# A change to a kernel

A Trainium2 kernel in raw Bass. Each change is traced through the code before it is run; then its result is given, and at the end why.

## The inputs

From the reference program:

~~~python
D_MODEL = 1024
BATCH = 1
SEQ = 256
DEPTH = 2
N_MIXERS = 3
BLOCK = 128
RMS_EPS = 1e-6
SWA_HEADS = 16
SWA_KV_HEADS = 2
SWA_HEAD_DIM = 64
SWA_WINDOW = 128
REL_BUCKETS = 32
REL_MAX_DIST = 128
SB_HEADS = 16
SB_HEAD_DIM = 64
MLA_HEADS = 16
MLA_NOPE_DIM = 64
MLA_ROPE_DIM = 32
MLA_V_DIM = 64
MLA_Q_RANK = 384
MLA_KV_RANK = 256
ROPE_THETA = 10000.0
FFN_DIM = 2816
N_EXPERTS = 8
TOP_K = 2
EXPERT_DIM = 3584
kernel_name = 'hybrid_swa_stickbreak_mla_moe_trunk'
_drawn_inputs = setup_inputs
def setup_inputs(seed: int = 0) -> dict:
    key = jax.random.key(seed)
    ks = jax.random.split(key, 24)
    f32 = jnp.float32
    nA, nB, nC = _n_layers_of(0), _n_layers_of(1), _n_layers_of(2)
    n_dense, n_moe = len(range(0, DEPTH, 2)), len(range(1, DEPTH, 2))
    def w(k, shape, fan_in):
        return jax.random.normal(k, shape, f32) * (fan_in ** -0.5)
    def gain(k, shape):
        return 1.0 + 0.02 * jax.random.normal(k, shape, f32)
    qkv_a = (SWA_HEADS + 2 * SWA_KV_HEADS) * SWA_HEAD_DIM
    mla_down = MLA_Q_RANK + MLA_KV_RANK + MLA_ROPE_DIM
    return {
        'x': jax.random.normal(ks[0], (BATCH, SEQ, D_MODEL), f32),
        'rel_bias': 0.5 * jax.random.normal(ks[1], (REL_BUCKETS, SWA_HEADS), f32),
        'attn_norm': gain(ks[2], (DEPTH, D_MODEL)),
        'ffn_norm': gain(ks[3], (DEPTH, D_MODEL)),
        'final_norm': gain(ks[4], (D_MODEL,)),
        'swa_w_qkv': w(ks[5], (nA, D_MODEL, qkv_a), D_MODEL),
        'swa_b_qkv': 0.02 * jax.random.normal(ks[6], (nA, qkv_a), f32),
        'swa_sinks': 0.5 * jax.random.normal(ks[7], (nA, SWA_HEADS), f32),
        'swa_w_o': w(ks[8], (nA, SWA_HEADS * SWA_HEAD_DIM, D_MODEL), SWA_HEADS * SWA_HEAD_DIM),
        'sb_w_qkv': w(ks[9], (nB, D_MODEL, 3 * SB_HEADS * SB_HEAD_DIM), D_MODEL),
        'sb_w_o': w(ks[10], (nB, SB_HEADS * SB_HEAD_DIM, D_MODEL), SB_HEADS * SB_HEAD_DIM),
        'mla_w_down': w(ks[11], (nC, D_MODEL, mla_down), D_MODEL),
        'mla_q_norm': gain(ks[12], (nC, MLA_Q_RANK)),
        'mla_w_uq': w(ks[13], (nC, MLA_Q_RANK, MLA_HEADS * (MLA_NOPE_DIM + MLA_ROPE_DIM)), MLA_Q_RANK),
        'mla_kv_norm': gain(ks[14], (nC, MLA_KV_RANK)),
        'mla_w_ukv': w(ks[15], (nC, MLA_KV_RANK, MLA_HEADS * (MLA_NOPE_DIM + MLA_V_DIM)), MLA_KV_RANK),
        'mla_w_o': w(ks[16], (nC, MLA_HEADS * MLA_V_DIM, D_MODEL), MLA_HEADS * MLA_V_DIM),
        'ffn_w_gate': w(ks[17], (n_dense, D_MODEL, FFN_DIM), D_MODEL),
        'ffn_w_up': w(ks[18], (n_dense, D_MODEL, FFN_DIM), D_MODEL),
        'ffn_w_down': w(ks[19], (n_dense, FFN_DIM, D_MODEL), FFN_DIM),
        'moe_router': w(ks[20], (n_moe, D_MODEL, N_EXPERTS), D_MODEL),
        'moe_w_gate': w(ks[21], (n_moe, N_EXPERTS, D_MODEL, EXPERT_DIM), D_MODEL),
        'moe_w_up': w(ks[22], (n_moe, N_EXPERTS, D_MODEL, EXPERT_DIM), D_MODEL),
        'moe_w_down': w(ks[23], (n_moe, N_EXPERTS, EXPERT_DIM, D_MODEL), EXPERT_DIM),
    }
def setup_inputs(seed=0):
    import zlib
    import numpy as np
    out = dict(_drawn_inputs(seed))
    spreads = {}
    factors = {'final_norm': 2.872, 'swa_sinks': 5.349}
    for name, (base, spread) in spreads.items():
        noise = np.random.default_rng([zlib.crc32(name.encode()), seed]).standard_normal(out[name].shape)
        drawn = base * np.exp(spread * noise) if base else spread * noise
        out[name] = __import__('jax').numpy.asarray(drawn.astype(out[name].dtype))
    for name, factor in factors.items():
        out[name] = (out[name] * factor).astype(out[name].dtype)
    return out
~~~

## The kernel

This version passes the check below. Parts that the changes do not touch are left out, as marked.

~~~python
from contextlib import ExitStack
import numpy as np
import concourse.bass as bass
from concourse import mybir
F32 = mybir.dt.float32
F32R = mybir.dt.float32r
I32 = mybir.dt.int32
U32 = mybir.dt.uint32
ALU = mybir.AluOpType
ACT = mybir.ActivationFunctionType
AX = mybir.AxisListType
P = 128
SEQ, D = 256, 1024
TB = SEQ // P
DT = D // P
HALF = 512
DH = D // HALF
# ... lines 18 to 21 left out
GROUP = 4
# ... lines 23 to 27 left out
QUAD = 32
GROUPS = P // QUAD
CHUNKS = 3
CAP = CHUNKS * QUAD
# ... lines 32 to 34 left out
SPAN_TILES = SPAN // P
OUT = D // GROUPS
SLOTS = 8
SLOT = EDIM
# ... lines 39 to 52 left out
HALF_T = DT // 2
# ... lines 54 to 63 left out
        kind, b = name[1:]
        return kind != "down" and b < FFN_BLOCKS - 1 and (kind, b) != ("gate", 0)
    return name in (("q1", 1), ("k1", 0), ("k1", 1))
def unit_ends():
    ends, at = [], {}
    def add(name, *keys):
# ... lines 70 to 74 left out
    for kind, b in block_order(FFN_BLOCKS):
# ... lines 76 to 113 left out
    for tb in range(TB):
# ... lines 115 to 132 left out
        self.at, self.fills, self.frees, self.next = {}, [0] * 8, [0] * 8, 0
    def use(self, key, bank=None, counted=True):
        if bank is None:
            bank = self.next
            self.next = (bank + 1) % 8
        self.at[key] = (bank, self.fills[bank], self.frees[bank])
        self.fills[bank] += 1
        self.frees[bank] += counted
LAST = H // GROUP - 1
def plan():
# ... lines 143 to 171 left out
    for tb, bank in enumerate((4, 5)):
        u.use(("wo0", 0, tb), bank)
    u.use(("oT0", 1), 6)
    for tb, bank in enumerate((2, 7)):
# ... lines 176 to 186 left out
        for kind in ("gate", "up"):
# ... lines 188 to 194 left out
    for tb in range(TB):
# ... lines 196 to 211 left out
        for tb in range(TB):
# ... lines 213 to 215 left out
    for dh in range(DH):
        for tb in range(TB):
            u.use(("wo1", dh, tb), (4, 5, 0, 1)[2 * dh + tb])
    transposed("xT", (2, 3, 6, 7))
    u.use("quad logits", 4)
    u.use("logits", 5)
    u.use("places", 0)
    u.use(("first gather", 0), 1)
    u.use(("first gather", 1), 5)
    u.use("first slots", 7)
    fills, frees = list(u.fills), list(u.frees)
    for kind in ("g", "u"):
        for b in range(2 * CHUNKS):
            u.use((kind, b), b)
        if kind == "g":
# ... lines 231 to 243 stand in the diff
    def __init__(self, engine, sem):
        self.engine, self.sem, self.n, self.i, self.each = engine, sem, 0, None, 0
    def mark(self, instruction):
        instruction.then_inc(self.sem, 1)
        self.n += 1
    def settle(self):
        self.engine.wait_ge(self.sem, self.n if self.i is None else self.i * self.each + self.n)
# ... lines 251 to 256 left out
def build(nc, a):
    ctx = ExitStack()
    with ctx:
        def sb(name, shape, dt=F32):
            return ctx.enter_context(nc.sbuf_tensor(name, shape, dt))
        def sem(name):
            return ctx.enter_context(nc.semaphore(name))
        unit_size = HALF_T * HALF
        raw_area = sb("raw_area", [P, RAW * unit_size])
        x = sb("x", [P, TB, D])
        h = sb("h", [P, TB, D])
        qT = sb("qT", [P, FT, SEQ])
        kv_area = sb("kv_area", [P, 4096])
# ... lines 270 to 277 left out
        gain_row = sb("gain_row", [P, D])
# ... lines 279 to 287 left out
        sumsq = sb("sumsq", [P, TB, DH])
# ... lines 289 to 300 left out
        picks = sb("picks", [P, 12, TB])
        crowd = sb("crowd", [P, 8])
        posm = sb("posm", [P, TB, E])
        comb = sb("comb", [P, TB, E])
        pcol = sb("pcol", [P, TB, 1])
        top = sb("top", [P, TB, E])
# ... lines 307 to 317 stand in the diff
        with nc.sbuf_tensor("split_area", [P, split_size + input_size + 6 * HALF], F32R) as split_area:
            pass
        late_area = sb("late_area", [P, split_size + input_size + 6 * HALF])
        def place_of(area, n):
            return area[:, n * unit_size:(n + 1) * unit_size].rearrange("p (t n) -> p t n", t=HALF_T)
# ... lines 323 to 325 left out
        inT = split_area[:, split_size:split_size + input_size].rearrange("p (a t s) -> p a t s", a=2, t=DT)
# ... lines 327 to 329 left out
        slots = [area[:, n * SLOT:(n + 1) * SLOT] for area in (raw_area, late_area) for n in range(SLOTS // 2)]
        first_rows = gain_row[0:2 * DT, HALF + SEQ:HALF + SEQ + P]
        minus_ones = early_area[:, 0:P]
        other_rows = early_area[0:OTHERS, P:2 * P]
        router = early_area[:, :].rearrange("p (t e) -> p t e", t=DT)
        ident = ident_tile[:, :]
        tri = consts[:, C_TRI:C_TRI + P]
        before = consts[:, C_BEFORE:C_BEFORE + P]
# ... lines 338 to 341 left out
        bias_mask = kv_area[:, :].rearrange("p (h k) -> p h k", h=H)
# ... lines 343 to 345 left out
        gains = [c for n in range(2) for c in (first_columns[:, n * DT:(n + 1) * DT],
                                               columns[:, QKV_TILES + n * DT:QKV_TILES + (n + 1) * DT])]
# ... lines 348 to 357 left out
        kT = kv_area[:, 0:2048].rearrange("p (t s) -> p t s", t=FT)
        v_sb = kv_area[:, 2048:4096].rearrange("p (t s) -> p t s", t=TB)
# ... lines 360 to 372 left out
        act_up = work[:, 0:CHUNKS * SPAN].rearrange("p (c f) -> p c f", c=CHUNKS)
        w0 = CHUNKS * SPAN
        place = work[:, w0:w0 + TB * CAP].rearrange("p (t s) -> p t s", t=TB)
        w0 += TB * CAP
        x_gained = [work[:, w0 + n * HALF:w0 + (n + 1) * HALF] for n in range(TB)]
        w0 = (SLOTS // 2) * SLOT
        gathered = late_area[:, w0:w0 + DT * CAP].rearrange("p (t s) -> p t s", t=DT)
# ... lines 380 to 400 stand in the diff
        high_done = sem("high_done")
        low_done = sem("low_done")
        units_used = sem("units_used")
        minus_sinks_ready = sem("minus_sinks_ready")
        first_biases_ready = sem("first_biases_ready")
# ... lines 406 to 436 left out
        h_ready = sem("h_ready")
# ... lines 438 to 457 left out
        h_stored = sem("h_stored")
        weights_ready = sem("weights_ready")
        rows_gathered = sem("rows_gathered")
        slots_ready = sem("slots_ready")
        pool_steps = sem("pool_steps")
# ... lines 463 to 468 left out
        def begin(pe, key, i=None):
            b, _, n = USES[key]
            if looped(key):
                pe.wait_ge(psum_free[b], i * FREES[b] + n)
            elif n > 0:
                pe.wait_ge(psum_free[b], n)
            return bank[:, b, :]
        def filled(ins, key):
            ins.then_inc(psum_full[USES[key][0]], 1)
        def full(eng, key, i=None):
            b, n, _ = USES[key]
            eng.wait_ge(psum_full[b], i * FILLS[b] + (n + 1) if looped(key) else n + 1)
            return bank[:, b, :]
        def freed(ins, key):
            ins.then_inc(psum_free[USES[key][0]], 1)
        def taken(eng, key, i=None):
            b, _, n = USES[key]
            eng.wait_ge(psum_free[b], i * FREES[b] + (n + 1) if looped(key) else n + 1)
# ... lines 487 to 498 left out
        for kind in ("gate", "up"):
            for n in range(2):
                narrow[AT[("ffn", kind, FFN_BLOCKS - 1)] + n] = FFN - (FFN_BLOCKS - 1) * HALF
        def make_high(act, n):
# ... lines 503 to 507 left out
            nc.scalar.copy(high[n % SPLIT][:, :, 0:c], raw[r][:, :, 0:c]).then_inc(high_done, 1)
        def make_high_halves(act, n):
            r, c = n % RAW, narrow.get(n, HALF)
            act.wait_ge(raw_full[r], 16)
            for part, signal in ((0, half_high), (1, high_done)):
                tiles = slice(part * HALF_T // 2, (part + 1) * HALF_T // 2)
                nc.scalar.copy(high[n % SPLIT][:, tiles, 0:c], raw[r][:, tiles, 0:c]).then_inc(signal, 1)
        def make_low_halves(dve, n, halves):
            r, c = n % RAW, narrow.get(n, HALF)
            for part, made, signal in ((0, half_high, half_low), (1, high_done, low_done)):
                dve.wait_ge(made, halves if part == 0 else n + 1)
# ... lines 519 to 551 left out
        def _(sp):
            for tb in range(TB):
                sp.dma_start(x[:, tb, :], a["x"][0, tb * P:(tb + 1) * P, :]).then_inc(x_loaded[tb], 16)
            def load(n, dst, src):
                if n >= RAW:
                    sp.wait_ge(low_done, n - RAW + 1)
                sp.dma_start(dst, src).then_inc(raw_full[n % RAW], 16)
            def row_half(n, w, k, c0, c1):
                r0 = k * HALF_T * P
# ... lines 561 to 570 left out
            def quarters(n, w, c0):
                for k in range(2):
                    for dh in range(DH):
                        m, r0, lo = n + DH * k + dh, k * HALF_T * P, c0 + dh * HALF
                        load(m, raw[m % RAW][:, :, :],
                             w[r0:r0 + HALF_T * P, lo:lo + HALF].rearrange("(t p) n -> p t n", p=P))
            def rows(n, w, r0, r1):
# ... lines 578 to 583 left out
            sp.dma_start(consts[:, P:C_COLS], a["consts"][:, P:C_COLS]).then_inc(consts_loaded, 16)
            deep_half(AT["q0"] + 2, w, HALF)
            sp.wait_ge(rows_stored, 16)
            sp.dma_start(hankel,
                         bass.AP(bias_dram, 1, [[1, P], [2 * WINDOW, H], [1, WINDOW]])).then_inc(hankel_loaded, 16)
            deep_half(AT["q0"] + 3, w, HALF + SEQ)
            quarters(AT["wo0"], a["swa_w_o"][0], 0)
            for kind, b in block_order(FFN_BLOCKS):
# ... lines 592 to 594 left out
                else:
                    (rows if kind == "down" else columns)(AT[("ffn", kind, b)], a["ffn_w_" + kind][0], lo, hi)
# ... lines 597 to 599 left out
            quarters(AT["v1"], a["sb_w_qkv"][0], 2 * D)
            quarters(AT["wo1"], a["sb_w_o"][0], 0)
            def slot_clear(m):
                if m < SLOTS // 2:
                    last = -(-(m + 1) * SLOT // unit_size)
                    sp.wait_ge(low_done, N_MOE - RAW + last)
                else:
                    full(sp, ("wo1", 0 if m == SLOTS // 2 else DH - 1, TB - 1))
            def expert_loads(e, i):
                for m in range(LOADS):
                    if m >= SLOTS:
                        load_used(sp, m - SLOTS, 0 if i is None else i)
                    elif i is None:
                        slot_clear(m)
                    else:
                        load_used(sp, m - SLOTS + LOADS, i - 1)
# ... lines 616 to 623 stand in the diff
                    w = a["moe_w_down"][0][bass.ds(e, 1), r0:r0 + SPAN, :].rearrange("o f d -> (o f) d")
                    middle = SPAN_TILES // 2 * P
                    half = w[middle:middle + P, part * HALF:(part + 1) * HALF]
                    tiles = w[0:middle, :] if part == 0 else w[middle + P:SPAN, :]
                    if part == 1:
                        sp.dma_start(slot[:, 0:HALF], half).then_inc(arrived, 16)
                    c0 = part * HALF
                    sp.dma_start(slot[:, c0:c0 + middle * D // P].rearrange("p (t n) -> p t n", n=D),
                                 tiles.rearrange("(t p) n -> p t n", p=P)).then_inc(arrived, 16)
                    if part == 0:
                        sp.dma_start(slot[:, SLOT - HALF:SLOT], half).then_inc(arrived, 16)
            expert_loads(0, None)
            with sp.Fori(1, E) as i:
                expert_loads(i, i)
            sp.wait_ge(items_ready, 1)
            items = sp.value_load(n_items[0:1, 0:1], min_val=E, max_val=PASSES * E)
            with sp.If(items > E):
                with sp.Fori(E, items, E) as before_pass:
                    with sp.Fori(0, E) as e:
                        expert_loads(e, before_pass + e)
            sp.wait_ge(summed, (items - 1) * SUMS + SUM_STARTS)
            for tb in range(TB):
                sp.dma_start(x[:, tb, :], sum_rows(tb * P, (tb + 1) * P)).then_inc(x_back, 16)
            for tb in range(TB):
                for dh in range(DH):
                    if dh == 0:
                        sp.wait_ge(h_ready, TB * DH * (len(NORMS) - 1 - LATE) + tb + 1)
                    else:
                        sp.wait_ge(half_scaled, tb + 1)
                    cols = slice(dh * HALF, (dh + 1) * HALF)
                    sp.dma_start(a["out"][0, tb * P:(tb + 1) * P, cols], h[:, tb, cols]).then_inc(stored, 16)
            sp.wait_ge(stored, 16 * TB * DH)
        @block.gpsimd
        def _(pool):
# ... lines 658 to 663 left out
            taken(pool, "bias rows")
# ... lines 665 to 672 left out
            for n in range(2):
                heads = slice(n * H // 2, (n + 1) * H // 2)
# ... lines 675 to 680 left out
            taken(pool, "columns")
# ... lines 682 to 686 left out
            nc.gpsimd.tensor_tensor(router[:, :, 0:E], router[:, :, 0:E],
                                    gains[3].unsqueeze(2).to_broadcast([P, DT, E]), ALU.mult).then_inc(router_ready, 1)
            for n in range(FT):
                pool.wait_ge(fail_ready, n + 1)
                if n >= 2:
                    for half in range(2):
                        full(pool, ("z", n - 2, half))
# ... lines 694 to 711 stand in the diff
                pool.wait_ge(summed, i * SUMS + SUM_STARTS)
                for c in range(CHUNKS):
                    if c != 1:
                        taken(pool, ("y", c // 2), i)
                    pool.sem_inc(pool_steps, 1)
                    pool.indirect_dma_start(out=sum_dram[:, :],
                                            out_offset=bass.IndirectOffsetOnAxis(slot_row[c][:, 0:1], 0),
                                            in_=y_sb[:, c, :], in_offset=None, compute_op=ALU.add).then_inc(summed, 16)
            rows_for_next(items - 1)
            pool.wait_ge(gain_loaded, 16 * (len(NORMS) - LATE))
            pool.wait_ge(x_added, DH)
            nc.gpsimd.tensor_tensor(x_gained[0], x[:, 0, HALF:D], gain_row[:, HALF:D], ALU.mult).then_inc(half_gained[0], 1)
        @block.scalar
        def _(act):
            def load_gain(k):
                name, layer = NORMS[k]
                row = a[name].rearrange("(o d) -> o d", o=1) if layer is None else a[name][layer:layer + 1]
                if k > LATE:
                    act.wait_ge(h_ready, TB * DH * (k - LATE))
                act.dma_start(gain_row[:, :], row.to_broadcast([P, D])).then_inc(gain_loaded, 16)
# ... lines 732 to 734 left out
            steps = Steps(act, act_steps)
            def added(name):
                return lambda tb, dh: taken(act, (name, dh, tb))
# ... lines 738 to 783 left out
            def input_part_high(name, j):
                b = full(act, (name, j))
                nc.scalar.copy(inT_high[:, 2 * j:2 * j + 2, :].rearrange("p t s -> p (t s)"), b).then_inc(input_high_ready, 1)
# ... lines 787 to 858 left out
            def ffn_high(b):
# ... lines 860 to 868 left out
                nc.scalar.copy(hidden(b)[0], f_prod[:, 0:cols]).then_inc(f_high_ready, 1)
# ... lines 870 to 929 left out
            def routed_part(j):
                b = full(act, ("xT", j))
                freed(nc.scalar.copy(routed[:, 2 * j:2 * j + 2, :].rearrange("p t s -> p (t s)"), b), ("xT", j))
            norm(3, added("wo1"), lambda: (routed_part(1), routed_part(3)))
            nc.scalar.preload_act_table(ACT.Exp)
            load_gain(4)
# ... lines 936 to 955 stand in the diff
                item(i)
            k = len(NORMS) - 1
            nc.scalar.preload_act_table(ACT.Sqrt)
            for n in range(TB * DH):
                act.wait_ge(x_added, n + 1)
                squares(n // DH, n % DH)
            act.wait_ge(total_sq_ready, TB * (k + 1))
            nc.scalar.activation(root[:, :], total_sq[:, :], ACT.Sqrt, scale=1.0 / D, bias=eps[:, :]).then_inc(root_ready, TB)
            act.wait_ge(rstd_ready, 1)
            for tb in range(TB):
                act.wait_ge(half_gained[tb], 1)
                nc.scalar.mul(h[:, tb, HALF:D], x_gained[tb], rstd[:, k, tb:tb + 1]).then_inc(half_scaled, 1)
        @block.vector
        def _(dve):
            V = nc.vector
            steps = Steps(dve, dve_steps)
# ... lines 972 to 976 left out
            def add_to_x(key, tb, dh, i=None, scale=None):
                b = full(dve, key, i)
                part = x[:, tb, dh * HALF:(dh + 1) * HALF]
                if scale is None:
                    ins = V.tensor_tensor(part, part, b, ALU.add)
                else:
                    ins = V.scalar_tensor_tensor(part, b, scale, part, ALU.mult, ALU.add)
                freed(ins, key)
# ... lines 985 to 988 left out
            def norm(k, name=None, unit=None):
                def sum_of_halves(tb, sums):
                    dve.wait_ge(sumsq_ready, sums)
                    V.tensor_tensor(total_sq[:, tb:tb + 1], sumsq[:, tb, 0:1], sumsq[:, tb, 1:2],
                                    ALU.add).then_inc(total_sq_ready, 1)
# ... lines 994 to 999 left out
                def scaled(tb, halves=range(DH)):
                    for dh in halves:
                        cols = slice(dh * HALF, (dh + 1) * HALF)
                        V.scalar_tensor_tensor(h[:, tb, cols], x[:, tb, cols], rstd[:, k, tb:tb + 1], gain_row[:, cols],
                                               ALU.mult, ALU.mult).then_inc(h_ready, 1)
# ... lines 1005 to 1028 left out
            def input_part_low(name, j):
                inputs[0] += 1
                dve.wait_ge(input_high_ready, inputs[0])
                part = slice(2 * j, 2 * j + 2)
# ... lines 1033 to 1043 left out
            def row_scales(k, unit=None):
                dve.wait_ge(sumsq_ready, TB * DH * (k + 1))
                V.tensor_tensor(total_sq[:, :], sumsq[:, :, 0], sumsq[:, :, 1], ALU.add).then_inc(total_sq_ready, TB)
# ... lines 1047 to 1051 left out
                V.tensor_tensor(diagonal, ident.unsqueeze(1).to_broadcast([P, TB, P]),
                                rstd[:, k, :].unsqueeze(2).to_broadcast([P, TB, P]), ALU.mult).then_inc(diagonal_ready, 1)
# ... lines 1054 to 1059 left out
            def late_norm(k, name, unit, early, scales=(None, None)):
                def add(dh, tb):
# ... lines 1062 to 1104 left out
            V.tensor_scalar(minus_sinks[:, :].rearrange("p (g f j) -> p g f j", g=H // GROUP, f=2),
                            sinks[:, :].rearrange("p (g j f) -> p g f j", g=H // GROUP, f=2),
                            -1.0, None, ALU.mult).then_inc(minus_sinks_ready, 1)
            spread_scales(0)
            b = full(dve, "columns")
            V.tensor_scalar(first_biases[:, :], b[:, 0:2], SCALE, None, ALU.mult).then_inc(first_biases_ready, 1)
# ... lines 1111 to 1121 left out
            def biased(g):
# ... lines 1123 to 1125 left out
                for kind, c0, c1 in (("s1", 0, 2 * P), ("s0", 2 * P, 3 * P)):
                    for half in range(2):
                        first = GROUP * g + half
# ... lines 1129 to 1156 left out
            V.tensor_tensor(qT[:, 0:2, :], b.rearrange("p (t s) -> p t s", t=2), by_token(spread),
                            ALU.mult).then_inc(first_queries_ready, 1)
# ... lines 1159 to 1199 left out
            for kind, b in block_order(FFN_BLOCKS):
                if whole_depth(("ffn", kind, b)):
                    for c in range(2):
                        cols = slice(c * HALF, (c + 1) * HALF)
                        n = AT[("ffn", kind, b)] + c
                        if kind == "gate":
                            halves_added(("fg", b, c), n, f_gate[:, cols])
                            gate = f_gate[:, cols].rearrange("p (t s) -> p t s", t=2)
                            V.tensor_tensor(gate, gate, by_token(spread), ALU.mult).then_inc(gate_scaled, 1)
                        else:
# ... lines 1210 to 1213 left out
                            V.tensor_tensor(f_prod[:, cols], f_silu[:, cols], f_up[:, cols], ALU.mult).then_inc(prod_ready, 1)
# ... lines 1215 to 1236 left out
                elif kind == "down" and b < FFN_BLOCKS - 2:
                    ffn_low(b + 1)
                    if b == 1:
                        V.tensor_scalar(mask_scale[:, :], ident, -MASKED, None, ALU.mult).then_inc(masks_ready, 1)
# ... lines 1241 to 1244 left out
            for j in range(FT // 2):
                if j >= 2:
                    sums = head_sums[j % 2]
                    halves_added(("q1", j), AT["q1"] + j, sums)
                    V.scalar_tensor_tensor(qT[:, 2 * j:2 * j + 2, :], sums.rearrange("p (t s) -> p t s", t=2), SCALE,
                                           by_token(spread), ALU.mult, ALU.mult).then_inc(heads_ready, 1)
# ... lines 1251 to 1257 left out
            def keys_scaled(j):
                V.tensor_tensor(kT[:, 2 * j:2 * j + 2, :], head_sums[j % 2].rearrange("p (t s) -> p t s", t=2),
                                by_token(spread), ALU.mult).then_inc(heads_ready, 1)
# ... lines 1261 to 1311 left out
            def link(ins):
                steps.mark(ins)
                steps.settle()
# ... lines 1315 to 1326 left out
            freed(V.tensor_tensor(logits, b[:, 0:TB * E].rearrange("p (t e) -> p t e", t=TB), wide(rstd[:, 3, :]), ALU.mult),
                  "logits")
            taken(dve, "logits")
            for tb in range(TB):
                ins = V.max(top[:, tb, :], logits[:, tb, :])
            link(ins)
            for tb in range(TB):
                ins = V.max_index(top_at[:, tb, :], top[:, tb, :], logits[:, tb, :])
            link(ins)
            link(V.tensor_copy(R[2], top_at[:, :, :]))
# ... lines 1337 to 1340 left out
            link(ins)
            V.tensor_tensor(R[6], R[1], R[4], ALU.add).then_inc(picks_ready, 1)
            last_scaled[1]()
            b = full(dve, "places")
            link(V.scalar_tensor_tensor(posm[:, :, :], b[:, 0:TB * E].rearrange("p (t e) -> p t e", t=TB), 1.0, R[6],
                                        ALU.add, ALU.mult))
            for tb in range(TB):
                ins = V.tensor_scalar(place[:, tb, :], iota[:, 1:CAP + 1], posm[:, tb, 0:1], None, ALU.is_equal)
            ins.then_inc(place_ready, 1)
            last_scaled[2]()
            def choose(e):
                steps.mark(V.tensor_copy(pcol[:, :, :], posm[:, :, e]))
                steps.settle()
                for tb in range(TB):
                    ins = V.tensor_scalar(place[:, tb, :], iota[:, 1:CAP + 1], pcol[:, tb, :], None, ALU.is_equal)
# ... lines 1356 to 1370 stand in the diff
                link(V.tensor_tensor(slot_spare[:, :], slot_spare[:, :], slot_rows, ALU.add))
                for c in range(CHUNKS):
                    V.tensor_copy(slot_row[c][:, :], slot_spare[:, c:c + 1]).then_inc(slots_ready, 1)
                here = posm[:, :, bass.ds(i & (E - 1), 1)]
                steps.mark(V.tensor_scalar(here, here, -float(CAP), None, ALU.add))
# ... lines 1376 to 1383 stand in the diff
                    weight = slot_sum[:, b // 2, 1:2]
                    freed(V.scalar_tensor_tensor(swiglu_part(b), p[:, 0:PART], weight, swiglu_part(b), ALU.mult, ALU.mult),
                          ("u", b))
# ... lines 1387 to 1393 stand in the diff
                for c in range(CHUNKS):
                    ins = V.tensor_scalar(place_back[:, c, :], iota, slot_token[:, c:c + 1], None, ALU.is_equal)
                ins.then_inc(place_back_ready, 1)
                dve.wait_ge(x_back, 16 * TB)
                for tb in range(TB):
                    dve.wait_ge(scattered, tb + 1)
                    for dh in range(DH):
                        first = tb * GROUPS + 2 * dh
                        part = x[:, tb, dh * HALF:(dh + 1) * HALF].rearrange("p (q n) -> p q n", q=2)
                        V.tensor_tensor(part, part, bank[:, first:first + 2, 0:OUT], ALU.add).then_inc(x_added, 1)
            ins = V.tensor_reduce(crowd[:, 0:1], b[:, TB * E:(TB + 1) * E], axis=AX.X, op=ALU.max)
            freed(ins, "places")
            taken(dve, "places")
            for n in range(1, PASSES):
                V.tensor_scalar(crowd[:, n:n + 1], crowd[:, 0:1], float(n * CAP), float(E), ALU.is_gt, ALU.mult)
            link(V.memset(crowd[:, PASSES:PASSES + 1], float(E)))
            link(V.tensor_reduce(crowd[:, PASSES + 1:PASSES + 2], crowd[:, 1:PASSES + 1], axis=AX.X, op=ALU.add))
            V.tensor_copy(n_items[:, :], crowd[:, PASSES + 1:PASSES + 2]).then_inc(items_ready, 1)
            dve.wait_ge(gap_exp, 1)
            link(V.tensor_scalar(K[6], K[5], 1.0, None, ALU.add))
            link(V.reciprocal(K[7], K[6]))
            link(V.tensor_tensor(K[8], K[5], K[7], ALU.mult))
            link(V.tensor_tensor(R[7], R[1], wide(K[7]), ALU.mult))
# ... lines 1417 to 1427 stand in the diff
                steps.loop(i, 7)
                item(i)
                steps.end()
            steps.after(items - 1)
            last_rows_added()
            k = len(NORMS) - 1
            dve.wait_ge(gain_loaded, 16 * (k - LATE + 1))
            dve.wait_ge(x_added, TB * DH)
            V.tensor_tensor(x_gained[1], x[:, 1, HALF:D], gain_row[:, HALF:D], ALU.mult).then_inc(half_gained[1], 1)
            dve.wait_ge(sumsq_ready, len(NORM_ORDER) * (k + 1))
            V.tensor_tensor(total_sq[:, :], sumsq[:, :, 0], sumsq[:, :, 1], ALU.add).then_inc(total_sq_ready, TB)
# ... lines 1439 to 1441 left out
            for tb in range(TB):
                V.scalar_tensor_tensor(h[:, tb, 0:HALF], x[:, tb, 0:HALF], rstd[:, k, tb:tb + 1], gain_row[:, 0:HALF],
                                       ALU.mult, ALU.mult).then_inc(h_ready, 1)
        @block.tensor
        def _(pe):
            def mm(out, lhsT, rhs, start, stop, **kw):
                return nc.tensor.matmul(out, lhsT, rhs, start=start, stop=stop, **kw)
# ... lines 1449 to 1454 left out
            def product(out, left, right, start, stop, **kw):
                mm(out, left[0], right[0], start, False, **kw)
# ... lines 1457 to 1593 left out
            def keys_and_values_flipped():
# ... lines 1595 to 1597 left out
                for tb in range(TB):
                    ins = mm(b[:, tb * P:(tb + 1) * P], kv_rows[:, tb, 0:KV * HD], flip, tb == 0, tb == TB - 1,
                             skip_group_check=True)
# ... lines 1601 to 1700 left out
            def ffn_down(b):
                n0 = AT[("ffn", "down", b)]
                pe.wait_ge(f_low_ready, b + 1)
                for k in range(end(("ffn", "down", b)) - n0 + 1):
# ... lines 1705 to 1707 left out
                    steps = [(tb, s, dh) for tb in range(TB) for s in range(2) for dh in range(DH)]
                    if b == FFN_BLOCKS - 1:
                        steps = [(tb, s, dh) for dh in range(DH) for tb in range(TB) for s in range(2)]
                    for tb, s, dh in steps:
                        key = ("fy", dh, tb)
                        first = b == 0 and k == 0 and s == 0
# ... lines 1714 to 1738 left out
            def sb_scores(n):
# ... lines 1740 to 1748 left out
                for half in range(2):
                    diagonal = z[half].rearrange("p (k s) -> p k s", k=TB)[:, :, 0:P]
                    ins = mm(diagonal, mask_scale[:, :], mask_tri[:, :].unsqueeze(1).to_broadcast([P, TB, P]), False, False,
                             skip_group_check=True)
# ... lines 1753 to 1825 left out
            for dh in range(DH):
                for tb in range(TB):
                    taken(pe, ("wo1", dh, tb))
                    for t in range(dh * HALF_T, (dh + 1) * HALF_T):
                        key = ("xT", t // 2)
                        b = begin(pe, key) if tb == 0 and t % 2 == 0 else bank[:, USES[key][0], :]
                        c = t % 2 * SEQ + tb * P
                        ins = nc.tensor.transpose(b[:, c:c + P], x[:, tb, t * P:(t + 1) * P], ident)
                        if tb == TB - 1 and t % 2 == 1:
                            filled(ins, key)
            pe.wait_ge(router_ready, 1)
            b = begin(pe, "quad logits")
            for t in range(DT):
                if t % 2 == 0:
                    taken(pe, ("xT", t // 2))
                j = t % 4
                ins = mm(b[j * QUAD:(j + 1) * QUAD, 0:SEQ], router[:, t, :], routed[:, t, :], t < 4, t >= 4,
                         skip_group_check=True)
            filled(ins, "quad logits")
            b = begin(pe, "logits")
            taken(pe, "quad logits")
            for tb in range(TB):
                ins = mm(b[:, tb * E:(tb + 1) * E], quad_logits[:, tokens(tb)], fold, tb == 0, tb == TB - 1,
                         skip_group_check=True)
            filled(ins, "logits")
            keep_clock("places", 1)
            pe.wait_ge(picks_ready, 1)
            chosen = route[:, 6, :, :].rearrange("p t e -> p (t e)")
            b = begin(pe, "places")
# ... lines 1855 to 1880 stand in the diff
                    for c in range(CHUNKS):
                        ins = mm(b[quad(c), 0:3], place[:, tb, quad(c)], token[:, tb, :], tb == 0, tb == TB - 1,
                                 skip_group_check=True)
                filled(ins, key)
            def load(m, i):
                pe.wait_ge(load_full[m % SLOTS], i * LANDED[-1] + LANDED[m // SLOTS])
                return slots[m % SLOTS]
# ... lines 1888 to 1890 left out
            def gate_or_up(kind, m0, i):
                def part(b, t, w):
                    key = (kind, b)
                    out = begin(pe, key, i) if t == 0 else bank[:, USES[key][0], :]
                    w = w.rearrange("p (b j f) -> p j b f", j=GROUPS, f=QUAD)
                    for j in range(GROUPS):
                        ins = mm(out[quad(j), 0:PART].rearrange("p (b f) -> p b f", f=QUAD), gathered[:, t, quad(b // 2)],
                                 w[:, j, b % 2 * BLOCKS // 2:(b % 2 + 1) * BLOCKS // 2, :], t == 0, t == DT - 1,
                                 skip_group_check=True)
                    if t == DT - 1:
                        filled(ins, key)
                    return ins
                joint = DT if kind == "g" else DT - 2
                for t in range(joint):
                    w = load(m0 + t, i)
                    for b in range(2 * CHUNKS):
                        ins = part(b, t, w)
                    load_done(ins, m0 + t)
                last = [(t, load(m0 + t, i)) for t in range(joint, DT)]
                for b in range(2 * CHUNKS):
                    for t, w in last:
                        ins = part(b, t, w)
                        if b == 2 * CHUNKS - 1:
                            load_done(ins, m0 + t)
            def expert_down(i):
                for j in range(GROUPS):
                    m = 2 * DT + 2 * j
                    w = [load(m, i), None]
                    for s in range(SPAN_TILES):
                        if s == SPAN_TILES // 2:
                            w[1] = load(m + 1, i)
                        for c in range(CHUNKS):
                            n = j * SPAN_TILES + s
                            if n % (BLOCKS // 2) == 0:
                                pe.wait_ge(hidden_ready, i * (2 * CHUNKS) + (2 * c + n // (BLOCKS // 2) + 1))
                            first, final = (j, s) == (0, 0), (j, s) == (GROUPS - 1, SPAN_TILES - 1)
                            key = ("y", c // 2)
                            out = begin(pe, key, i) if first and c != 1 else bank[:, USES[key][0], :]
                            cols = slice(c % 2 * OUT, (c % 2 + 1) * OUT)
                            for q in range(GROUPS):
                                part, c0 = divmod(s * D + q * OUT, SLOT)
                                ins = mm(out[quad(q), cols], hidden_turned[:, c, n * QUAD:(n + 1) * QUAD], w[part][:, c0:c0 + OUT],
                                         first and c != 1, final, skip_group_check=True)
                            if final and c > 0:
                                filled(ins, key)
# ... lines 1936 to 1945 stand in the diff
                slot_sums("next", i)
                gate_or_up("u", DT, i)
                expert_down(i)
            def last_scattered(i):
# ... lines 1950 to 1957 stand in the diff
                            ins = mm(bank[:, tb * GROUPS + q, 0:OUT], place_back[quad(q), c, tokens(tb)],
                                     y_sb[quad(q), c, :], c == 0, c == CHUNKS - 1, skip_group_check=True)
                    ins.then_inc(scattered, 1)
            keep_clock(("first gather", 1), 1)
            pe.wait_ge(place_ready, 1)
            first_gather()
            pe.wait_ge(weights_ready, 1)
            slot_sums("first slots")
# ... lines 1966 to 1972 stand in the diff
INPUTS = ["x", "rel_bias", "attn_norm", "ffn_norm", "final_norm", "swa_w_qkv", "swa_b_qkv", "swa_sinks", "swa_w_o",
          "sb_w_qkv", "sb_w_o", "ffn_w_gate", "ffn_w_up", "ffn_w_down", "moe_router", "moe_w_gate", "moe_w_up",
          "moe_w_down"]
def kernel(**inputs):
    import concourse.bacc as bacc
# ... lines 1978 to 1982 left out
    a = {name: nc.dram_tensor(f"in_{name}", v.shape, F32, kind="ExternalInput").ap() for name, v in arrays.items()}
    a["out"] = nc.dram_tensor("result", (1, SEQ, D), F32, kind="ExternalOutput").ap()
# ... lines 1985 to 1987 left out
~~~

## The check

Each version is built for the chip and then run in the instruction-level simulator with its race detector on. The run must end, and the outputs must be finite and agree with the reference within bounds. A version can fail by a data race, a semaphore race, a deadlock, NaN or inf, wrong values, a read of memory that it has not written, or a refusal by the build. The simulator fills memory that was never written with NaN and refuses most reads of bytes that still belong to an earlier tile.

## Change 1, to the kernel above

~~~diff
--- before.py
+++ after.py
@@ -231,13 +231,11 @@
             u.use("next", 7)
     for n in range(2):
         u.use(("y", n), 6 + n)
-    u.use(("gather", 0), 1)
-    u.use(("gather", 1), 5)
     fills = [b - a for a, b in zip(fills, u.fills)]
     frees = [b - a for a, b in zip(frees, u.frees)]
     return u.at, fills, frees
 USES, FILLS, FREES = plan()
-IN_LOOP = {"g", "u", "y", "next", "gather"}
+IN_LOOP = {"g", "u", "y", "next"}
 def looped(key):
     return (key if isinstance(key, str) else key[0]) in IN_LOOP
 class Steps:
@@ -307,11 +305,13 @@
         top_at = sb("top_at", [P, TB, E], U32)
         token = sb("token", [P, TB, 3])
         next_slots = sb("next_slots", [P, 3])
+        next_sum = sb("next_sum", [P, CHUNKS, 3])
         slot_sum = sb("slot_sum", [P, CHUNKS, 3])
+        quarter = sb("quarter", [P, CHUNKS])
         slot_spare = sb("slot_spare", [P, CHUNKS])
         slot_row = [sb(f"slot_row{c}", [P, 1], I32) for c in range(CHUNKS)]
         slot_token = sb("slot_token", [P, CHUNKS])
-        next_token = sb("next_token", [P, 1], I32)
+        next_row = [sb(f"next_row{c}", [P, 1], I32) for c in range(CHUNKS)]
         n_items = sb("n_items", [P, 1], I32)
         split_size = 2 * SPLIT * unit_size
         input_size = 2 * DT * SEQ
@@ -380,21 +380,25 @@
         w0 = split_size + input_size
         hidden_turned = late_area[:, w0:w0 + CHUNKS * SPAN].rearrange("p (c f) -> p c f", c=CHUNKS)
         y_sb = qT[:, 0:CHUNKS, 0:OUT]
-        h_rows = kv_area[0:CAP, 0:D]
+        h_rows = kv_area[:, 0:CHUNKS * OUT].rearrange("p (c n) -> p c n", c=CHUNKS)
         quad_logits = kv_area[:, D:D + SEQ]
         place_back = kv_area[:, D:D + CHUNKS * SEQ].rearrange("p (c s) -> p c s", c=CHUNKS)
         slot_rows = consts[:, C_SLOT:C_SLOT + CHUNKS]
         minus_slot_rows = consts[:, C_SLOT + CHUNKS:C_SLOT + 2 * CHUNKS]
         bank = ctx.enter_context(nc.psum_tensor("bank", [P, 8, HALF], F32))
         bias_dram = nc.dram_tensor("bias_dram", [H, 2 * WINDOW], F32)
-        h_dram = nc.dram_tensor("h_dram", [SEQ, D], F32)
+        h_dram = nc.dram_tensor("h_dram", [SEQ * GROUPS, OUT], F32)
         sum_dram = nc.dram_tensor("sum_dram", [(SEQ + CAP) * GROUPS, OUT], F32)
+        def whole_rows(dram, r0, r1):
+            return dram[r0 * GROUPS:r1 * GROUPS, :].rearrange("(r q) n -> r (q n)", q=GROUPS)
         def sum_rows(r0, r1):
-            return sum_dram[r0 * GROUPS:r1 * GROUPS, :].rearrange("(r q) n -> r (q n)", q=GROUPS)
+            return whole_rows(sum_dram, r0, r1)
         load_full = [sem(f"load_full{n}") for n in range(SLOTS)]
         loads_used = sem("loads_used")
         scattered = sem("scattered")
         hidden_ready = sem("hidden_ready")
+        next_rows_ready = sem("next_rows_ready")
+        gathered_ready = sem("gathered_ready")
         x_added = sem("x_added")
         place_back_ready = sem("place_back_ready")
         raw_full = [sem(f"raw_full{n}") for n in range(RAW)]
@@ -616,8 +620,8 @@
                     slot, arrived = slots[m % SLOTS], load_full[m % SLOTS]
                     if m < 2 * DT:
                         kind, t = ("gate", "up")[m // DT], m % DT
-                        src = a["moe_w_" + kind][0][bass.ds(e, 1), t * P:(t + 1) * P, :].rearrange("o d f -> (o d) f")
-                        sp.dma_start(slot, src).then_inc(arrived, 16)
+                        src = a["moe_w_" + kind][0][bass.ds(e, 1), :, :].rearrange("o (q t f) n -> t (o q) f n", q=GROUPS, t=DT)
+                        sp.dma_start(slot, src[t]).then_inc(arrived, 16)
                         continue
                     j, part = (m - 2 * DT) // 2, m % 2
                     r0 = j * SPAN
@@ -694,18 +698,18 @@
                 nc.gpsimd.tensor_copy(fail_high[n % 2], soft[n % 2]).then_inc(fail_high_ready, 1)
             for tb in range(TB):
                 pool.wait_ge(h_ready, (tb + 1) * DH)
-                rows = slice(tb * P, (tb + 1) * P)
-                pool.dma_start(h_dram[rows, :], h[:, tb, :]).then_inc(h_stored, 16)
+                pool.dma_start(whole_rows(h_dram, tb * P, (tb + 1) * P), h[:, tb, :]).then_inc(h_stored, 16)
                 pool.dma_start(sum_rows(tb * P, (tb + 1) * P), x[:, tb, :]).then_inc(summed, 16)
             pool.dma_start(sum_rows(SEQ, SEQ + CAP), x[0:CAP, 0, :]).then_inc(summed, 16)
             pool.wait_ge(h_stored, 16 * TB)
             pool.wait_ge(items_ready, 1)
             items = pool.value_load(n_items[0:1, 0:1], min_val=E, max_val=PASSES * E)
             def rows_for_next(i):
-                taken(pool, "next", i)
-                pool.sem_inc(pool_steps, 1)
-                pool.indirect_dma_start(out=h_rows, out_offset=None, in_=h_dram[:, :],
-                                        in_offset=bass.IndirectOffsetOnAxis(next_token[0:CAP, 0:1], 0)).then_inc(rows_gathered, 16)
+                pool.wait_ge(next_rows_ready, i * CHUNKS + CHUNKS)
+                for c in range(CHUNKS):
+                    pool.sem_inc(pool_steps, 1)
+                    pool.indirect_dma_start(out=h_rows[:, c, :], out_offset=None, in_=h_dram[:, :],
+                                            in_offset=bass.IndirectOffsetOnAxis(next_row[c][:, 0:1], 0)).then_inc(rows_gathered, 16)
             with pool.Fori(0, items - 1) as i:
                 rows_for_next(i)
                 pool.wait_ge(slots_ready, i * CHUNKS + CHUNKS)
@@ -936,20 +940,17 @@
             act.wait_ge(gap_ready, 1)
             nc.scalar.activation(picks[:, 5, :], picks[:, 4, :], ACT.Exp).then_inc(gap_exp, 1)
             nc.scalar.preload_act_table(ACT.Silu)
-            def gathered_part(name, i=None):
-                b = full(act, (name, 0), i)
-                freed(nc.scalar.copy(gathered[:, 0:4, :], b[:, 0:4 * CAP].rearrange("p (t s) -> p t s", t=4)), (name, 0))
             def item(i):
                 for b in range(2 * CHUNKS):
                     p = full(act, ("g", b), i)
                     freed(nc.scalar.activation(swiglu_part(b), p[:, 0:PART], ACT.Silu), ("g", b))
-                gathered_part("gather", i)
                 act.wait_ge(summed, i * SUMS + SUM_STARTS)
                 p = full(act, ("y", 0), i)
                 freed(nc.scalar.copy(y_sb[:, 0:2, :], p.rearrange("p (c n) -> p c n", c=2)), ("y", 0))
                 p = full(act, ("y", 1), i)
                 freed(nc.scalar.copy(y_sb[:, 2, :], p[:, 0:OUT]), ("y", 1))
-            gathered_part("first gather")
+            b = full(act, ("first gather", 0))
+            freed(nc.scalar.copy(gathered[:, 0:4, :], b[:, 0:4 * CAP].rearrange("p (t s) -> p t s", t=4)), ("first gather", 0))
             act.wait_ge(items_ready, 1)
             items = act.value_load(n_items[0:1, 0:1], min_val=E, max_val=PASSES * E)
             with act.Fori(0, items) as i:
@@ -1356,15 +1357,15 @@
                 ins.then_inc(place_ready, 1)
             def choose_weights(e):
                 V.tensor_copy(token[:, :, 1:2], comb[:, :, e]).then_inc(weights_ready, 1)
-            def gathered_part(name, i=None):
-                b = full(dve, (name, 1), i)
-                freed(V.tensor_copy(gathered[:, 4:8, :], b[:, 0:4 * CAP].rearrange("p (t s) -> p t s", t=4)), (name, 1))
+            def slots_spread():
+                steps.settle()
+                for j in range(GROUPS):
+                    for c in range(CHUNKS):
+                        ins = V.tensor_copy(next_sum[j * QUAD:(j + 1) * QUAD, c, :], next_slots[c * QUAD:(c + 1) * QUAD, :])
+                link(ins)
             def item(i):
                 dve.wait_ge(summed, i * SUMS + SUM_STARTS)
-                for j in range(GROUPS):
-                    for c in range(CHUNKS):
-                        ins = V.tensor_copy(slot_sum[j * QUAD:(j + 1) * QUAD, c, :], next_slots[c * QUAD:(c + 1) * QUAD, :])
-                link(ins)
+                link(V.tensor_copy(slot_sum[:, :, :], next_sum[:, :, :]))
                 link(V.tensor_tensor(slot_spare[:, :], slot_sum[:, :, 2], minus_slot_rows, ALU.mult))
                 link(V.scalar_tensor_tensor(slot_spare[:, :], slot_sum[:, :, 0], float(GROUPS), slot_spare[:, :],
                                             ALU.mult, ALU.add))
@@ -1376,8 +1377,12 @@
                 choose(bass.ds((i + 1) & (E - 1), 1))
                 choose_weights(bass.ds((i + 1) & (E - 1), 1))
                 p = full(dve, "next", i)
-                steps.mark(V.tensor_copy(next_slots[0:CAP, :], p[0:CAP, 0:3]))
-                freed(V.tensor_copy(next_token[0:CAP, :], p[0:CAP, 0:1]), "next")
+                freed(V.tensor_copy(next_slots[0:CAP, :], p[0:CAP, 0:3]), "next")
+                taken(dve, "next", i)
+                slots_spread()
+                for c in range(CHUNKS):
+                    V.scalar_tensor_tensor(next_row[c][:, :], next_sum[:, c, 0:1], float(GROUPS), quarter[:, c:c + 1],
+                                           ALU.mult, ALU.add).then_inc(next_rows_ready, 1)
                 for b in range(2 * CHUNKS):
                     p = full(dve, ("u", b), i)
                     taken(dve, ("g", b), i)
@@ -1387,7 +1392,10 @@
                     taken(dve, ("u", b), i)
                     V.transpose(hidden_turned[:, b // 2, b % 2 * PART:(b % 2 + 1) * PART],
                                 swiglu_part(b)).then_inc(hidden_ready, 1)
-                gathered_part("gather", i)
+                dve.wait_ge(rows_gathered, i * (16 * CHUNKS) + 16 * CHUNKS)
+                for c in range(CHUNKS):
+                    V.transpose(gathered[:, :, c * QUAD:(c + 1) * QUAD],
+                                h_rows[:, c, :].rearrange("p (t f) -> p t f", t=DT)).then_inc(gathered_ready, 1)
             def last_rows_added():
                 link(V.tensor_scalar(slot_token[:, :], slot_sum[:, :, 2], -float(SEQ), float(SEQ), ALU.mult, ALU.add))
                 link(V.tensor_tensor(slot_token[:, :], slot_token[:, :], slot_sum[:, :, 0], ALU.add))
@@ -1417,11 +1425,13 @@
             link(V.tensor_tensor(R[8], R[4], wide(K[8]), ALU.mult))
             link(V.tensor_tensor(comb[:, :, :], R[7], R[8], ALU.add))
             choose_weights(slice(0, 1))
-            gathered_part("first gather")
+            b = full(dve, ("first gather", 1))
+            freed(V.tensor_copy(gathered[:, 4:8, :], b[:, 0:4 * CAP].rearrange("p (t s) -> p t s", t=4)), ("first gather", 1))
             b = full(dve, "first slots")
-            steps.mark(V.tensor_copy(next_slots[0:CAP, :], b[0:CAP, 0:3]))
-            steps.settle()
-            freed(V.tensor_copy(next_token[0:CAP, :], b[0:CAP, 0:1]), "first slots")
+            freed(V.tensor_copy(next_slots[0:CAP, :], b[0:CAP, 0:3]), "first slots")
+            taken(dve, "first slots")
+            slots_spread()
+            link(V.tensor_tensor(quarter[:, :], slot_rows, minus_slot_rows, ALU.add))
             dve.wait_ge(items_ready, 1)
             items = dve.value_load(n_items[0:1, 0:1], min_val=E, max_val=PASSES * E)
             with dve.Fori(0, items) as i:
@@ -1855,26 +1865,20 @@
             mm(b[:, 0:2 * E], before, chosen, True, False, skip_group_check=True)
             mm(b[:, E:3 * E], ones[:, :], chosen, False, False, skip_group_check=True)
             filled(mm(b[:, 2 * E:3 * E], ones[:, :], chosen[:, 0:E], False, True, skip_group_check=True), "places")
-            def first_gather():
-                for q in range(2):
-                    pe.wait_ge(h_ready, TB + 1 + q)
-                    b = begin(pe, ("first gather", q))
-                    for n in range(4):
-                        for tb in range(TB):
-                            t = 4 * q + n
-                            ins = mm(b[:, n * CAP:(n + 1) * CAP], h[:, tb, t * P:(t + 1) * P], place[:, tb, :],
-                                     tb == 0, tb == TB - 1)
-                    filled(ins, ("first gather", q))
-            def transposed_rows(i):
-                pe.wait_ge(rows_gathered, i * 16 + 16)
-                for q in range(2):
-                    b = begin(pe, ("gather", q), i)
-                    for n in range(4):
-                        t = 4 * q + n
-                        ins = nc.tensor.transpose(b[:, n * CAP:(n + 1) * CAP], h_rows[:, t * P:(t + 1) * P], ident[0:CAP, 0:CAP])
-                    filled(ins, ("gather", q))
             def quad(j):
                 return slice(j * QUAD, (j + 1) * QUAD)
+            def first_gather():
+                outs = [begin(pe, ("first gather", part)) for part in range(2)]
+                for tb in range(TB):
+                    pe.wait_ge(h_ready, DH * (tb + 1))
+                    for part in range(2):
+                        for n in range(HALF_T):
+                            for q in range(GROUPS):
+                                c0 = q * OUT + (part * HALF_T + n) * QUAD
+                                ins = mm(outs[part][quad(q), n * CAP:(n + 1) * CAP], h[:, tb, c0:c0 + QUAD], place[:, tb, :],
+                                         tb == 0 and n == 0, tb == TB - 1, skip_group_check=True)
+                        if tb == TB - 1:
+                            filled(ins, ("first gather", part))
             def slot_sums(key, i=None):
                 b = begin(pe, key, i)
                 for tb in range(TB):
@@ -1936,10 +1940,11 @@
                         if s == SPAN_TILES // 2:
                             load_done(ins, m)
                     load_done(ins, m + 1)
-                    if j == 1:
-                        transposed_rows(i)
-            def item(i):
-                begin(pe, ("g", 1), i)
+            def item(i, first=False):
+                if first:
+                    taken(pe, ("first gather", 0))
+                else:
+                    pe.wait_ge(gathered_ready, i * CHUNKS)
                 gate_or_up("g", 0, i)
                 pe.wait_ge(place_ready, i + 2)
                 pe.wait_ge(weights_ready, i + 2)
@@ -1950,8 +1955,8 @@
                 pe.wait_ge(place_back_ready, 1)
                 for n in range(2):
                     taken(pe, ("y", n), i)
-                for q in range(2):
-                    taken(pe, ("gather", q), i)
+                for b in range(2 * CHUNKS):
+                    taken(pe, ("u", b), i)
                 for tb in range(TB):
                     for c in range(CHUNKS):
                         for q in range(GROUPS):
@@ -1966,7 +1971,7 @@
             pe.wait_ge(items_ready, 1)
             items = pe.value_load(n_items[0:1, 0:1], min_val=E, max_val=PASSES * E)
             for e in range(E - 1):
-                item(e)
+                item(e, e == 0)
             with pe.Fori(E - 1, items) as i:
                 item(i)
             last_scattered(items - 1)
~~~

### Trace

1. Hunks in order.
- `plan`: drops the looped uses `("gather", 0/1)` of banks 1 and 5, and takes "gather" out of `IN_LOOP`.
- Tiles: adds `next_sum` [P,3,3], `quarter` [P,3] and `next_row[0..2]`; drops `next_token`.
- Views: `h_rows` becomes `kv_area[:, 0:768]` as [P,3,256], `h_dram` becomes [1024,256]. Two semaphores are added.
- SP: gate/up loads take rows by `(q t f)`.
- Pool: `h_dram` is stored through `whole_rows`; there are three gathers per item, behind `next_rows_ready`.
- ACT: the looped gather copy goes.
- DVE: `slots_spread`, the `slot_sum` copy, `next_row`, and transposes into `gathered`.
- PE: a new `first_gather`; `transposed_rows` is removed; the waits in `item` and `last_scattered` change.

2. Bank counts. With the gather uses gone, banks 0 to 5 each get g and u per item, so FILLS = FREES = 2. Bank 7 gets "next" and `("y",1)`, bank 6 gets `("y",0)`. Each has one `filled` and one `freed`: "next" is now freed by the single `next_slots` copy. `begin` for `("g",b)` at item i waits for the previous u to be freed, i*2 plus the base. The base for bank 5 still includes `("first gather",1)`. The counts agree.

3. Feature layout. The weight source `"o (q t f) n -> t (o q) f n"` with q=4, t=8 gives f=32. Partition 32q+f of load t therefore holds feature 256q+32t+f. `first_gather` uses `c0 = q*OUT + (part*HALF_T+n)*QUAD` into `quad(q)`, with t = 4*part+n, which is the same feature. For t=5, q=2 both give 512+160+f. The contraction pairs equal features, and the sum over t covers all 1024.

4. Is the load operand itself legal? `slot` is [128,3584] and `src[t]` is [4,32,3584]. The element counts match, and the destination's dim 0 walks 128 partitions in the same order as (q,f). The source is DRAM, so the partition rule does not touch it. The slowest dims are 128 and 4, which by the Trainium skill's DMA page limits the copy to 4 engines: slower, but complete. Each row is 14336 contiguous bytes, so descriptors stay far below 65,535. Whether the builder compares ranks is not shown by a printed line. This stays as a residual risk.

5. `first_gather` flags. For tb=0, n=0 each q issues start on its own quadrant. n=1..3 without start land in columns whose bits were just cleared, so they overwrite. tb=1 accumulates. The Trainium skill's PSUM page makes the zero region bank × written quadrant, so q=1's start does not clear q=0's. Bank 1 and bank 5 are separate. The last matmul of each part at tb=1 fills; the same page says matmuls complete in program order. All four quadrants and 384 columns are written before the copies.

6. `h` readiness. The new wait is `DH*(tb+1)`: 2, then 4. Pool's `pool.wait_ge(h_ready, (tb + 1) * DH)` before storing `h[:, tb, :]` shows the same token-block order, and the old waits 3 and 4 fit it. The total of 4 was needed before too, so no new cycle arises.

7. DVE step count. `steps.loop(i, 7)` requires seven marks per item. They are: `slot_sum` copy 1, multiply 2, scalar_tensor_tensor 3, add 4, `here` 5, `choose` 6, `slots_spread` link 7. The removed mark on `next_slots` and the new link on the `slot_sum` copy balance; the spread link only moved. Before the loop, the spread and `quarter` links are counted by `n` itself.

8. RAW on the new small tiles. The `next_slots` copy is freed, and `taken(dve, "next", i)` waits for it before `slots_spread`. In item 0 the wait needs base+1 on bank 7, and `("y",1)` cannot supply that increment since its fill comes after "next". The final spread copy is linked, so `next_row` reads settled `next_sum`. The first item's `next_sum` comes from "first slots" in the same way, and the link on `quarter` precedes the loop. `slot_sum` at the next item reads a `next_sum` last changed one item earlier, as intended.

9. Row numbers. A used slot's scatter row is 4*token + minus_slot_rows + slot_rows, which must equal 4*token + quarter; hence `quarter = slot_rows + minus_slot_rows` is the quarter number. Max is 4*255+3 = 1023, inside 1024 rows. An empty slot has token 0 and reads a valid row with weight 0. `whole_rows` stores token r as rows 4r..4r+3 of 256, and Pool waits `h_stored` for 32 before any gather.

10. Gather and transpose. Partition 32j+s of `h_rows[:, c, :]` holds 256 features from 256j of slot 32c+s. A DVE transpose works in 32×32 blocks: block t puts feature 256j+32t+f on partition 32j+f, column 32c+s. That is step 3's layout. Both operands are [128,8,32] in SBUF, fp32, starting at partition 0. The existing `hidden_turned` transpose already uses multi-block free dims; the strided 3-D output is new, and each run is one whole block of 32 values.

11. Semaphores by item. Item 0: DVE raises `next_rows_ready` to 3, Pool waits 3, three DMAs raise `rows_gathered` to 48, DVE waits 48 and raises `gathered_ready` to 3; PE item 1 waits 3. Item 4: 15, 15, 240, 240, 15; PE item 5 waits 15. Last item n-1: Pool runs `rows_for_next(items - 1)` after its loop, meeting DVE's last wait of 48n. Three DMAs share one semaphore, but only their full total is awaited, and the next three cannot issue before that wait passes. This meets the DMA page's warning on shared counts.

12. Overwrites. Could Pool replace `h_rows` while DVE transposes it? The next gather waits for a later `next_row` increment, behind the transposes and several linked steps on DVE's FIFO queue. Could DVE replace `next_row` during a gather? It waited for all 48 increments first. Could it replace `gathered` while PE reads? Each `full(dve, ("u", b), i)` ran first, and u's bank 5 is filled after both final loads, so every gate and up read is over.
`h_rows` ends at column 768, below `quad_logits` and `place_back` at 1024. The attention reads of `kv_area` are long past, via the chain through `("wo1", ...)` and routing.

13. PE start of item 0. `taken(pe, ("first gather", 0))` covers t=0..3 of `gathered`. Who covers t=4..7, copied by DVE from bank 5? At t=0, b=5, `begin(pe, ("g", 5), 0)` waits until bank 5 is freed by that copy, before any t≥4 read. This closes it.

14. Cycle test. DVE's final wait in item i needs Pool's gather i, which follows scatter i-1. That needs y(i-1) copied by ACT, from PE's previous item. PE item i needs only `gathered_ready` from DVE item i-1. Pool's scatter i needs y(i), whose `hidden_ready` increments precede DVE's gather wait. No edge returns. `pool_steps` is only incremented in printed lines.

15. The tail. `last_scattered` writes all eight banks. It waits both y frees and all six u frees, covering banks 0..7, replacing the removed gather waits. Its `place_back` and `y_sb` indexing is untouched.

16. Weighing. No certain fault was found. The riskiest new access is the DVE transpose into `gathered` beside PE's matmuls, closed by `full(dve, ("u", b), i)` on one side and `pe.wait_ge(gathered_ready, i * CHUNKS)` on the other. What remains is builder acceptance of the 3-D source against the 2-D slot and of the strided transpose output. The forecast is a pass.

Verdict before the run: it passes the check (chance of passing: 82 in 100).

### Result

The version passed the check. It also gave the right result on a Trainium2 chip.

## Why change 1 passed

A near version deadlocked:

~~~text
DeadlockException: Deadlock detected!
simulate(): machine quiescent with 8 timeline(s) still parked — deadlock:
  Core 0: PE waits for DVE, DVE waits for PE.
  The program has branches, so an instruction said to be still to come may never run.
  Core 0: PE is stuck at I-4866 (EventSemaphore, just before kernel.py:1458): h_ready (Sem173) is 4 and must be >= 6. DVE I-2316 (TensorScalarPtr, kernel.py:1453) would add 1, but comes 109 instructions after I-2125, where DVE is stuck; 1 more instruction would add to it.
[cut]
~~~

From that version to this one:

~~~diff
--- before.py
+++ after.py
@@ -1869,14 +1869,15 @@
                 return slice(j * QUAD, (j + 1) * QUAD)
             def first_gather():
-                pe.wait_ge(h_ready, TB + DH * TB)
-                for part in range(2):
-                    b = begin(pe, ("first gather", part))
-                    for n in range(4):
-                        for tb in range(TB):
-                            t = 4 * part + n
+                outs = [begin(pe, ("first gather", part)) for part in range(2)]
+                for tb in range(TB):
+                    pe.wait_ge(h_ready, DH * (tb + 1))
+                    for part in range(2):
+                        for n in range(HALF_T):
                             for q in range(GROUPS):
-                                ins = mm(b[quad(q), n * CAP:(n + 1) * CAP], h[:, tb, q * OUT + t * QUAD:q * OUT + (t + 1) * QUAD],
-                                         place[:, tb, :], tb == 0, tb == TB - 1, skip_group_check=True)
-                    filled(ins, ("first gather", part))
+                                c0 = q * OUT + (part * HALF_T + n) * QUAD
+                                ins = mm(outs[part][quad(q), n * CAP:(n + 1) * CAP], h[:, tb, c0:c0 + QUAD], place[:, tb, :],
+                                         tb == 0 and n == 0, tb == TB - 1, skip_group_check=True)
+                        if tb == TB - 1:
+                            filled(ins, ("first gather", part))
             def slot_sums(key, i=None):
                 b = begin(pe, key, i)
~~~

The change could most easily have broken at the PE wait that opens the first gather, before the expert loop. Pool's `pool.wait_ge(h_ready, (tb + 1) * DH)` asks for 2 and then 4, and the removed gather asked for `TB + 1 + q`, that is 3 and 4. The new `pe.wait_ge(h_ready, DH * (tb + 1))` also stops at 4.

The near version waited for `TB + DH * TB` = 6. Its message shows `h_ready` at 4. Only two increments remain, in DVE's final scaling of `h[:, tb, 0:HALF]`, 109 instructions beyond I-2125. DVE is parked there waiting for PE, likely on a bank the first gather or the slot sums must fill; the message does not print that wait. The rule is from the code and the message: an awaited count must be reachable from increments that do not need the waiter.

The same hunk moves `tb` outside `n`, which makes the start flag matter. By the PSUM page, start clears the written bits, not the data, of the whole bank on the written quadrant. `tb == 0 and n == 0` gives each bank and quadrant one start. A start at each n would clear the bits of the earlier n's columns, and tb=1 would overwrite their tb=0 sums instead of adding (not run). The near version's inner `tb` loop finished each n first, so its repeated starts did no such harm.

The trace in hindsight. The forecast was right. Step 6 decided it: the waits are 2 and 4, and earlier code already needed 4. Step 5 closed the start flag correctly.

Step 14 is false in "PE item i needs only `gathered_ready` from DVE item i-1". `begin(pe, ("g", b), i)` also needs the u banks freed by DVE item i-1, and PE further waits for `place_ready`, `weights_ready` and `hidden_ready` from DVE item i. Those increments precede DVE's `rows_gathered` wait, so no cycle follows.

The result settles the doubts of steps 4, 10 and 16: the 3-D load source and the strided transpose output were accepted and gave right values. Step 12's remark on attention reads and step 9's on empty slots rested partly on left-out lines.

To carry over. When a rewritten producer gets a new threshold on a running semaphore, count the increments reachable before its consumers need it. When the accumulation loop moves outside the column loop, check that each PSUM bank and quadrant has no more than one start.
